# A change to a kernel

A Trainium2 kernel in Tile. Each change is traced through the code before it is run; then its result is given, and at the end why.

## The inputs

From the reference program:

~~~python
D_MODEL = 1024
BATCH = 1
SEQ = 256
DEPTH = 2
M_HEADS = 4
M_HEAD_DIM = 256
M_WIDTH = M_HEADS * M_HEAD_DIM
M_CHUNK = 128
CONV_WIDTH = 5
ATT_SLOTS = 8
ATT_HEAD_DIM = 64
ATT_PATTERNS = ((128, 1), (512, 4), (2048, 16))
N_PATTERNS = 3
ATT_HEADS = ATT_SLOTS * N_PATTERNS
ATT_WIDTH = ATT_HEADS * ATT_HEAD_DIM
ATT_OUT = ATT_SLOTS * ATT_HEAD_DIM
D_FF = -(-8 * D_MODEL // (3 * 256)) * 256
DN_ALPHA = (2 * DEPTH) ** 0.25
DN_BETA = (8 * DEPTH) ** -0.25
LN_EPS = 1e-5
NEG = -1e30
IN_SECTIONS = (2 * M_WIDTH, M_WIDTH, M_WIDTH, 4 * M_HEADS, 3 * ATT_WIDTH, 2 * D_MODEL)
N_IN = sum(IN_SECTIONS)
SSM_HEAD_DIM = 64
SSM_HEADS = D_MODEL // SSM_HEAD_DIM
SSM_WIDTH = SSM_HEADS * SSM_HEAD_DIM
SSM_GROUPS = 2
SSM_STATE = 128
SSM_CONV = 7
SSM_CHUNK = 128
ATTN_HEAD_DIM = 64
ATTN_HEADS = D_MODEL // ATTN_HEAD_DIM
ATTN_KV_HEADS = ATTN_HEADS // 4
ATTN_WIDTH = ATTN_HEADS * ATTN_HEAD_DIM
KV_WIDTH = ATTN_KV_HEADS * ATTN_HEAD_DIM
WINDOW = 128
ATTN_BLOCK = 128
def setup_inputs(seed=0):
    out = dict(first_inputs(seed))
    for name, value in second_inputs(seed + 1).items():
        if name != "x":
            out[name + "_2"] = value
    return out
def setup_inputs(seed=0):
    import zlib
    import numpy as np
    out = dict(_drawn_inputs(seed))
    spreads = {}
    factors = {'conv_w': 3.649,
     'conv_b': 64.0,
     'gn_w': 32.603,
     'b_ada': 3.549,
     'conv_b_2': 3.745,
     'attn_sink_2': 8.0,
     'ffn_conv_b_2': 8.0}
    for name, (base, spread) in spreads.items():
        noise = np.random.default_rng([zlib.crc32(name.encode()), seed]).standard_normal(out[name].shape)
        drawn = base * np.exp(spread * noise) if base else spread * noise
        out[name] = __import__('jax').numpy.asarray(drawn.astype(out[name].dtype))
    for name, factor in factors.items():
        out[name] = (out[name] * factor).astype(out[name].dtype)
    return out
~~~

## The kernel

This version passes the check below. Parts that the changes do not touch are left out, as marked.

~~~python
from contextlib import ExitStack
import numpy as np
import concourse.bass as bass
import concourse.tile as tile
from concourse import mybir
from concourse._compat import with_exitstack
F32 = mybir.dt.float32
F32R = mybir.dt.float32r
AF = mybir.ActivationFunctionType
ALU = mybir.AluOpType
AX = mybir.AxisListType
P = 128
T = 256
D = 1024
DFF = 2816
NF = DFF // P
DEPTH = 2
ALPHA = (2 * DEPTH) ** 0.25
LN_EPS = 1e-5
RMS_EPS = 1e-6
NEG = -1e30
PATTERNS = ((128, 1), (512, 4), (2048, 16))
LOOKAHEAD = 2
SHARED1 = {512: 3, 1024: 5, 2048: 14, 4096: 6}
SHARED2 = {512: 3, 1024: 4, 2048: 14, 3072: 6, 4096: 2}
C_ID, C_TU, C_TL, C_MK = 0, 128, 256, 384
N_CST = 384 + 512
SEC = {"sh1": 0, "sc1": 1, "g1": 2, "sh2": 3, "sc2": 4, "g2": 5}
def gqa_heads():
    order = []
    for base in (0, 8):
        for i in range(4):
            order += [base + i, base + 4 + i]
    return order
# ... lines 35 to 50 left out
def ffn1_chunks(l):
    out = [("w13", l, f) for f in range(NF)]
    out += [("w2", l, c) for c in range(11)]
    return out
def mixer2_chunks(l):
    out = [("z", l, 0, kh) for kh in range(2)]
    out += [("x", l, 4), ("x", l, 5), ("x", l, 0), ("k2", l), ("q2", l, 0), ("v2", l), ("x", l, 1), ("q2", l, 1),
           ("x", l, 2), ("q2", l, 2), ("x", l, 3), ("q2", l, 3)]
    out += [("z", l, 1, kh) for kh in range(2)]
    out += [("w_o2", l, c) for c in range(8)]
    return out
def ffn2_chunks(l):
    out = [("up", l, f) for f in range(NF)]
    out += [("down", l, c) for c in range(11)]
    return out
def ada_chunks(l, names):
    return [("ada", l, SEC[n], q) for n in names for q in range(4)]
def spread(main, extra, first, last):
    out = list(main[:first])
    n, m, done = last - first, len(extra), 0
    for i in range(first, last):
        out.append(main[i])
        while done < m * (i + 1 - first) // n:
            out.append(extra[done])
            done += 1
    return out + list(main[last:])
def make_plan():
    plan = ada_chunks(0, ["sc1", "sh1"])
    for l in range(DEPTH):
        plan += spread(mixer1_chunks(l), ada_chunks(l, ["g1", "sc2", "sh2"]), 20, 46)
        nxt = ada_chunks(l + 1, ["sc1", "sh1"]) if l + 1 < DEPTH else []
        plan += spread(ffn1_chunks(l), ada_chunks(l, ["g2"]) + nxt, 2, 26)
    for l in range(DEPTH):
        plan += mixer2_chunks(l) + ffn2_chunks(l)
    return plan
def w2_units(c):
    units = [(kt, hf) for hf in range(2) for kt in range(NF)]
    return units[4 * c:4 * c + 4]
def wo2_units(c):
    units = [(kt, hf) for kt in range(8, 16) for hf in range(2)]
    units += [(kt, hf) for hf in range(2) for kt in range(8)]
    return units[4 * c:4 * c + 4]
# ... lines 93 to 99 left out
    def pack(mat, kts, cols):
        a = mat.reshape(-1, P, mat.shape[-1])
        return a[kts][:, :, cols].transpose(1, 0, 2).reshape(P, -1)
    def pack2(mat, kts, cols):
        n = len(cols) // 2
        return np.concatenate([pack(mat, kts, cols[:n]), pack(mat, kts, cols[n:])], axis=1)
    def units(mat, us):
        a = mat.reshape(-1, P, 2, 512)
        return np.concatenate([a[kt, :, hf] for kt, hf in us], axis=1)
# ... lines 109 to 162 left out
    def cols(a):
        return a.reshape(DEPTH, -1, P).transpose(0, 2, 1)
    def taps(a):
        return a.reshape(DEPTH, a.shape[1], -1, P).transpose(0, 3, 2, 1).reshape(DEPTH, P, -1)
# ... lines 167 to 175 left out
    tri = np.triu(np.ones((P, P), np.float32))
# ... lines 177 to 182 left out
    for tt in range(2):
# ... lines 184 to 208 left out
def two_blocks_kernel(ctx: ExitStack, tc: tile.TileContext, a: dict, out: bass.AP, stop=None):
    nc = tc.nc
    V, S, G, PE = nc.vector, nc.scalar, nc.gpsimd, nc.tensor
    plan = make_plan()
    cp = ctx.enter_context(tc.tile_pool(name="const", bufs=1))
    wp = ctx.enter_context(tc.tile_pool(name="weights", bufs=2))
    bp = ctx.enter_context(tc.tile_pool(name="big", bufs=8))
    pools = ExitStack()
    cur = {"tp": pools.enter_context(tc.tile_pool(name="tmp1", bufs=2)), "shared": SHARED1}
    lin = ctx.enter_context(tc.tile_pool(name="lin", bufs=4, space=bass.MemoryType.PSUM))
    sm = ctx.enter_context(tc.tile_pool(name="sm", bufs=4, space=bass.MemoryType.PSUM))
    dp = ctx.enter_context(tc.tile_pool(name="dram", bufs=2, space=bass.MemoryType.DRAM))
    def big(name, dt=F32, shape=(P, 8, 256)):
        return bp.tile(list(shape), dt, tag="b8", name=name)
    def tmp(shape, name, dt=F32, bufs=None, parts=P):
        tp, shared = cur["tp"], cur["shared"]
        size = 4 * int(np.prod(shape))
        if size > 256:
            size = next(z for z in shared if z >= size)
            return tp.tile([parts] + list(shape), dt, tag=f"s{size}", name=name, bufs=shared[size])
        return tp.tile([parts] + list(shape), dt, tag=f"t{size}", name=name, bufs=8 if size < 256 else 10)
    def bank(name):
        return sm.tile([P, 512], F32, tag="sm", name=name)
    def lbank(name):
        return lin.tile([P, 512], F32, tag="lin", name=name)
    cst = cp.tile([P, N_CST], F32, name="cst")
    nc.sync.dma_start(cst, a["cst"])
    ident = cst[:, C_ID:C_ID + P]
    triU = cst[:, C_TU:C_TU + P]
    triL = cst[:, C_TL:C_TL + P]
    mk = cst[:, C_MK:C_MK + 512]
    ones = cp.tile([P, P], F32, name="ones")
    V.memset(ones, 1.0)
    mhalf = cp.tile([P, 8], F32, name="mhalf")
    V.memset(mhalf, -0.5)
    x = cp.tile([P, 2, D], F32, name="xres")
    nc.sync.dma_start(x, a["x"])
    cact = cp.tile([P, 8], F32, name="cact")
# ... lines 247 to 250 left out
    for l in range(DEPTH):
        t_ = cp.tile([P, a["pv1"].shape[2]], F32, name=f"pv1_{l}")
        nc.sync.dma_start(t_, a["pv1"][l])
        pv1.append(t_)
    for l in range(DEPTH):
        t_ = cp.tile([P, a["pv2"].shape[2]], F32, name=f"pv2_{l}")
        G.dma_start(t_, a["pv2"][l])
        pv2.append(t_)
        t_ = cp.tile([P, 96], F32, name=f"rw2_{l}")
        G.dma_start(t_, a["rows2"][l:l + 1, :].to_broadcast([P, 96]))
        rw2.append(t_)
    def rowbc(l, off, n, tag, bufs):
        t_ = tmp([n], tag)
        G.dma_start(t_, a["rows1"][l:l + 1, off:off + n].to_broadcast([P, n]))
        return t_
    tc0 = cp.tile([P, 8], F32, name="tc0")
    S.activation(tc0, cact, AF.Tanh, scale=0.5)
    V.scalar_tensor_tensor(tc0, tc0, 1.0, cact, ALU.add, ALU.mult)
    V.tensor_scalar(cact, tc0, 0.5, None, ALU.mult)
    def powm(dst, src, n):
        G.tensor_tensor(out=dst, in0=src, in1=mhalf[:, :n], op=ALU.pow)
    scrt = dp.tile([16, 512], F32, tag="scrt", name="scrt", bufs=1)
    skew = dp.tile([P, 16 * 512], F32, tag="skew", name="skew", bufs=1)
    def rel_table():
        oh = tmp([512], "oh", parts=33)
        rb = tmp([16], "relb", parts=33)
        G.dma_start(oh, a["onehot"])
        G.dma_start(rb, a["relb"])
        ps = bank("rel")
        PE.matmul(ps[0:16, :], rb, oh, start=True, stop=True)
        rt = tmp([512], "rt", parts=16)
        V.tensor_copy(rt, ps[0:16, :])
        G.dma_start(scrt, rt)
        G.dma_start(skew, scrt.rearrange("(o h) x -> o (h x)", o=1).to_broadcast([P, 16 * 512]))
# ... lines 285 to 317 left out
    def emit_load(i):
        d = plan[i]
        raw = wp.tile([P, 2048], F32, tag="raw", name="raw", bufs=3)
# ... lines 321 to 325 left out
        for j in range(2):
            src = raw[:, j * 1024:(j + 1) * 1024]
            hi = wp.tile([P, 1024], F32R, tag="hi", name="hi", bufs=5)
            lo = wp.tile([P, 1024], F32R, tag="lo", name="lo", bufs=5)
# ... lines 330 to 333 left out
    def ensure(n):
        while st["emitted"] < min(n, len(plan)):
            emit_load(st["emitted"])
            st["emitted"] += 1
    deferred = []
    def defer(n, fn):
        deferred.append([n, fn])
    def tick():
        for e in deferred:
            e[0] -= 1
        while True:
            e = next((e for e in deferred if e[0] <= 0), None)
            if e is None:
                break
            deferred.remove(e)
            e[1]()
    def flush():
        while deferred:
            tick()
    def chunk(*d):
        i = st["used"]
        while plan[i][0] == "ada":
            i += 1
        assert plan[i] == d, (plan[i], d)
        st["used"] = i + 1
        ahead, j = 0, i + 1
        while ahead < LOOKAHEAD and j < len(plan):
            ahead += plan[j][0] != "ada"
            j += 1
        ensure(j)
        return ready.pop(i)
    def mm3(outp, sh, sl, mh, ml, first, last):
        PE.matmul(outp, sh, mh, start=first, stop=False)
        PE.matmul(outp, sh, ml, start=False, stop=False)
        PE.matmul(outp, sl, mh, start=False, stop=last)
    def half_views(half, n):
        return tuple(t_.rearrange("p (k n) -> p k n", n=n) for t_ in half)
# ... lines 371 to 386 left out
        def run(k, half, tt):
            hi, lo = half_views(half, 512)
            for i in range(2):
                kt = k + i
                sl = []
                for t_ in u:
                    v = t_[:, kt, :]
                    sl.append(v.rearrange("p (i r) -> p r i", r=2)[:, tt, :] if perm else v[:, tt * P:(tt + 1) * P])
                PE.matmul(outs[tt], sl[0], hi[:, i, :], start=kt == 0, stop=False)
                PE.matmul(outs[tt], sl[0], lo[:, i, :], start=False, stop=False)
                PE.matmul(outs[tt], sl[1], hi[:, i, :], start=False, stop=kt == 7)
        parts = [(k0 + 2 * j, half) for k0, w in ws for j, half in enumerate(w)]
# ... lines 399 to 406 left out
    def lin_units(ws, u, outs, first, last):
        def run(us, half, tt):
            hi, lo = half_views(half, 512)
            for i, (kt, hf) in enumerate(us):
                acth, actl = u(kt)
                o = outs[hf, tt]
                sh, sl = acth[:, tt * P:(tt + 1) * P], actl[:, tt * P:(tt + 1) * P]
                PE.matmul(o, sh, hi[:, i, :], start=kt == first, stop=False)
                PE.matmul(o, sh, lo[:, i, :], start=False, stop=False)
                PE.matmul(o, sl, hi[:, i, :], start=False, stop=kt == last)
        parts = [(us[2 * j:2 * j + 2], half) for w, us in ws for j, half in enumerate(w)]
# ... lines 418 to 421 left out
        else:
            for us, half in parts:
                for tt in range(2):
                    run(us, half, tt)
    def transpose_to(src, dst, scale, bias, tt):
        tk = slice(tt * P, (tt + 1) * P)
        for g in range(2):
# ... lines 429 to 448 left out
    def new_u():
        uh = big("uh", F32R)
        ul = big("ul", F32R)
        return uh, ul
    def norm_stats(tt, hf, stats):
        V.bn_stats(stats[:, tt, hf, :], x[:, tt, hf * 512:(hf + 1) * 512])
    def layer_norm(stats, tt, gr=None, br=None):
        mv = tmp([2], "lnmv")
        rs = tmp([1], "lnrs")
        V.bn_aggr(mv, stats[:, tt, :, :].rearrange("p a b -> p (a b)"))
        V.tensor_scalar(rs, mv[:, 1:2], LN_EPS, None, ALU.add)
        powm(rs, rs, 1)
        if gr is None:
            V.tensor_scalar(x[:, tt, :], x[:, tt, :], mv[:, 0:1], rs, ALU.subtract, ALU.mult)
        else:
            V.scalar_tensor_tensor(x[:, tt, :], x[:, tt, :], mv[:, 0:1], gr, ALU.subtract, ALU.mult)
            V.scalar_tensor_tensor(x[:, tt, :], x[:, tt, :], rs, br, ALU.mult, ALU.add)
    def affine(l, which):
        gr = rowbc(l, 6 * D + which * 2 * D, D, "gb", 1)
        for tt in range(2):
            G.tensor_tensor(out=x[:, tt, :], in0=x[:, tt, :], in1=gr, op=ALU.mult)
        br = rowbc(l, 6 * D + which * 2 * D + D, D, "gb", 1)
        for tt in range(2):
            G.tensor_tensor(out=x[:, tt, :], in0=x[:, tt, :], in1=br, op=ALU.add)
# ... lines 473 to 485 left out
    def norm_u(stats, coef):
        u = new_u()
        with tc.high_priority():
            for tt in range(2):
                layer_norm(stats, tt)
                transpose_to(x[:, tt, :], u, *coef, tt)
        return u
    def log1p_exp_neg(xin, n, tag):
# ... lines 494 to 498 left out
        S.activation(e, e, AF.Exp, scale=-1.0)
# ... lines 500 to 507 left out
        return p
    def small_weights(src, n, tag):
        raw = tmp([8 * n], tag + "r", bufs=1)
        hi = tmp([8 * n], tag + "h", F32R, bufs=1)
        lo = tmp([8 * n], tag + "l", F32R, bufs=1)
        G.dma_start(raw, src)
        S.activation(hi, raw, AF.Copy)
        V.tensor_tensor(lo, raw, hi.bitcast(F32), ALU.subtract)
        return hi.rearrange("p (k n) -> p k n", k=8), lo.rearrange("p (k n) -> p k n", k=8)
    def small_lin(w, u, n):
        hi, lo = w
        zt = bank("smz")
        for kt in range(8):
            mm3(zt[0:n, :T], hi[:, kt, :], lo[:, kt, :], u[0][:, kt, :], u[1][:, kt, :], kt == 0, kt == 7)
        zs_ = tmp([T], "smzs", parts=n)
        V.tensor_copy(zs_, zt[0:n, :T])
        ps = bank("smt")
        for tt in range(2):
            PE.transpose(ps[:, tt * n:(tt + 1) * n], zs_[:, tt * P:(tt + 1) * P], ident[0:n, 0:n])
        return ps
    def conv_silu(ps, nt, cw, cb, ntap, ct0, dst):
        acc = tmp([nt, T], "cacc")
        m = ntap // 2
# ... lines 531 to 543 left out
        S.activation(th, acc, AF.Tanh, scale=0.5)
        V.scalar_tensor_tensor(dst, th, 1.0, acc, ALU.add, ALU.mult)
    def mixer1(l, u):
# ... lines 547 to 566 left out
        def gates_b():
            cu = bank("cum")
            for e, terms in ((0, ((triU, 0),)), (2, ((ones, 0), (triU, 2))), (3, ((triL, 3),)),
                             (1, ((ones, 3), (triL, 1)))):
                for i, (lt, s) in enumerate(terms):
                    PE.matmul(cu[:, 4 * e:4 * e + 4], lt, ls[:, 4 * s:4 * s + 4], start=i == 0,
                              stop=i == len(terms) - 1)
            V.tensor_copy(bcum, cu[:, 0:16])
            V.tensor_tensor(gg.rearrange("p (e h) -> p e h", h=4), z4[:, :, 0, :],
                            bcum.rearrange("p (e h) -> p e h", h=4), ALU.subtract)
        def gates_c():
            tr = bank("gtr")
            for tt in range(2):
                PE.transpose(tr[0:8, tt * P:(tt + 1) * P], gg[:, tt * 8:tt * 8 + 8], ident)
            gr = tmp([T], "gr8", parts=8)
            V.tensor_copy(gr, tr[0:8, :T])
            scr = dp.tile([8, T], F32, tag="scrg", name="scrg")
            G.dma_start(scr, gr)
            G.dma_start(grow, scr.rearrange("(o h) t -> o h t", o=1).to_broadcast([P, 8, T]))
# ... lines 586 to 590 left out
        def att_values(g):
            vb = [lbank("avl"), lbank("avl")]
            for kh in range(2):
                lin_mv([(4 * kh, chunk("a_v", l, g, kh))], u, vb, perm=True)
                tick()
            v = vt[:, g] if g < 2 else vt2
            for tt in range(2):
                S.activation(v[:, tt, :], vb[tt], AF.Copy)
            va.append(v)
# ... lines 600 to 602 left out
        def head(h, qT, kT, v):
            hc = (h % 2) * 256
            s = {}
            def scores():
# ... lines 607 to 611 left out
                E = tmp([2, 2, T], "mE")
# ... lines 613 to 643 left out
            def trans():
                tr = bank("mpt")
                for tt in range(2):
                    for c in range(2):
                        PE.transpose(tr[:, c * T + tt * P:c * T + (tt + 1) * P], s["p"][:, tt, c * P:(c + 1) * P],
                                     ident)
                pt = tmp([2, T], "mPT")
                S.activation(pt, tr.rearrange("p (c t) -> p c t", c=2), AF.Copy)
                s["pt"] = pt
# ... lines 653 to 672 left out
            def fin():
                tr = bank("mht")
                for c in range(2):
                    for tt in range(2):
                        PE.transpose(tr[:, c * T + tt * P:c * T + (tt + 1) * P], s["hg"][:, tt, c * P:(c + 1) * P],
                                     ident)
                for c in range(2):
                    ct = 2 * h + c
                    S.activation(ya[0][:, ct, :], tr[:, c * T:(c + 1) * T], AF.Copy, scale=gnh[:, ct:ct + 1])
                    V.scalar_tensor_tensor(ya[1][:, ct, :], tr[:, c * T:(c + 1) * T], gnh[:, ct:ct + 1],
                                           ya[0][:, ct, :].bitcast(F32), ALU.mult, ALU.subtract)
            for i, fn in enumerate((scores, trans, pv_, fin)):
                defer(1 + i, fn)
        for hp in range(2):
# ... lines 687 to 690 left out
            for tt in range(2):
                S.activation(oth[:, tt, hp * 512:(hp + 1) * 512], ob[tt], AF.Tanh, scale=0.5)
            vb = [lbank("mvl"), lbank("mvl")]
            for kh in range(2):
# ... lines 695 to 697 left out
            for tt in range(2):
                S.activation(v[:, tt, :], vb[tt], AF.Copy)
            for h in (2 * hp, 2 * hp + 1):
                qk = []
                for i, nm in enumerate(("m_q", "m_k")):
                    ps, = lin_st(chunk(nm, l, h), u)
                    t_ = tmp([2, T], nm, bufs=2)
                    conv_silu(ps, 2, conv_w, conv_b, 5, 8 * i + 2 * h, t_)
                    qk.append(t_)
                    tick()
                head(h, qk[0], qk[1], v)
                if h < 3:
                    att_values(h)
        ybt = big("yb", F32R)
        yb = (ybt[:, 0:4], ybt[:, 4:8])
        def slots(j, qk):
# ... lines 714 to 717 left out
            def score(i):
                def run():
                    h0 = 64 * i
                    for tt in range(2):
                        e = 2 * tt + i
                        b_ = tmp([512], "abias")
                        nc.sync.dma_start(b_, a["bt"][2 * j + i][:, tt, :])
                        sp = bank("as")
                        q = [qk[g][h0:h0 + 64, 0, tt * P:(tt + 1) * P] for g in range(3)]
                        PE.matmul(sp[:, 0:T], q[0], qk[0][h0:h0 + 64, 1, :], start=True, stop=True)
                        for g in (1, 2):
                            c0 = 128 + 128 * g
                            PE.matmul(sp[:, c0:c0 + P], q[g], qk[g][h0:h0 + 64, 1, tt * P:(tt + 1) * P],
                                      start=True, stop=True)
                        pt = tmp([512], "aP", bufs=4)
                        V.tensor_tensor_reduce(pt, sp, b_, -1.0, -2 * NEG, ALU.add, ALU.min,
                                               nm[:, e:e + 1])
                        S.activation(pt, pt, AF.Exp, scale=-1.0, bias=nm[:, e:e + 1], accum_out=sums[:, e:e + 1])
                        s[i, tt] = pt
                return run
            def trans():
                V.reciprocal(r, sums)
                for i in range(2):
                    for tt in range(2):
# ... lines 742 to 745 left out
                        if tt:
                            S.activation(pt, tr, AF.Copy)
                        else:
                            V.tensor_copy(pt, tr)
                        s["t", i, tt] = pt
            def pv_():
# ... lines 752 to 761 left out
                V.tensor_tensor(os_, o[:, 0:256].rearrange("p (e d) -> p e d", d=64),
                                r.rearrange("p (e o) -> p e o", o=1).to_broadcast([P, 4, 64]), ALU.mult)
                s["o"] = os_.rearrange("p e d -> p (e d)")
            def fin():
                tr = bank("aot")
                for tt in range(2):
                    PE.transpose(tr[:, tt * P:(tt + 1) * P], s["o"][:, tt * P:(tt + 1) * P], ident)
                src = tr[:, 0:T].rearrange("p (r i) -> p r i", r=2)
                dh = yb[0][:, j, :].rearrange("p (i r) -> p r i", r=2)
                dl = yb[1][:, j, :].rearrange("p (i r) -> p r i", r=2)
                S.activation(dh, src, AF.Copy)
                V.tensor_tensor(dl, src, dh.bitcast(F32), ALU.subtract)
            for n_, fn in ((1, score(0)), (2, score(1)), (3, trans), (4, pv_), (5, fin)):
                defer(n_, fn)
        for j in range(4):
            qk = [tmp([2, T], "aqk") for _ in range(3)]
            for g in range(3):
                ps, = lin_st(chunk("a_qk", l, j, g), u)
                src = ps.rearrange("p (c i r) -> p c r i", c=2, r=2)
                dst = qk[g].rearrange("p c (r i) -> p c r i", r=2)
                S.activation(dst[:, 0], src[:, 0], AF.Copy, scale=0.125)
                V.tensor_copy(dst[:, 1], src[:, 1])
                tick()
            slots(j, qk)
        gab = []
        for c in range(8):
            if c % 4 == 0:
                gab.append(big("gab", shape=(P, 4, 2, T)))
            ps, = lin_st(chunk("gab", l, c), u)
            S.activation(gab[c // 4][:, c % 4].rearrange("p x t -> p (x t)"), ps, AF.Tanh, scale=0.5)
            tick()
        flush()
        for c in range(2):
            for i, ps in enumerate(lin_st(chunk("w_b", l, c), yb, nk=4)):
                gb = gab[c][:, 2 * i:2 * i + 2, 1, :]
                V.scalar_tensor_tensor(gb, gb, 1.0, ps.rearrange("p (c t) -> p c t", c=2), ALU.add, ALU.mult)
        m = new_u()
        for c in range(4):
# ... lines 800 to 804 left out
            mh, ml = (t_[:, 2 * c:2 * c + 2, :] for t_ in m)
            S.activation(mh, ga, AF.Copy)
            V.tensor_tensor(ml, ga, mh.bitcast(F32), ALU.subtract)
        stats = tmp([2, 2, 6], "lnst")
# ... lines 809 to 814 left out
    def residual(yo, hf, gr, stats):
        c = slice(hf * 512, (hf + 1) * 512)
        with tc.high_priority():
            for tt in range(2):
                t_ = tmp([512], "rest")
                V.scalar_tensor_tensor(t_, yo[tt], 0.5, gr[:, c], ALU.mult, ALU.mult)
                V.scalar_tensor_tensor(x[:, tt, c], x[:, tt, c], ALPHA, t_, ALU.mult, ALU.add)
                norm_stats(tt, hf, stats)
    def ff_tiles():
        hs = [big("ffh", F32R) for _ in range(3)]
        ls_ = [big("ffl", F32R) for _ in range(3)]
        return lambda kt: (hs[kt // 8][:, kt % 8, :], ls_[kt // 8][:, kt % 8, :])
    def ffn_in(kind, l, u, tail):
        for f in range(NF):
            tail(f, lin_st(chunk(kind, l, f), u)[0])
    def ffn_out(kind, l, act, done):
        outs = {(hf, tt): lbank("ffo") for hf in range(2) for tt in range(2)}
        for c in range(9):
            lin_units([(chunk(kind, l, c), w2_units(c))], act, outs, 0, NF - 1)
            if c == 5:
                done(0, [outs[0, 0], outs[0, 1]])
        lin_units([(chunk(kind, l, c), w2_units(c)) for c in (9, 10)], act, outs, 0, NF - 1)
        done(1, [outs[1, 0], outs[1, 1]])
    def ffn1(l, u):
        act = ff_tiles()
        def tail(f, ps):
            th = tmp([T], "fth")
            S.activation(th, ps[:, :T], AF.Tanh, scale=0.5)
            V.scalar_tensor_tensor(th, th, 1.0, ps[:, :T], ALU.add, ALU.mult)
            gt = tmp([T], "fgt")
            V.tensor_tensor(gt, th, ps[:, T:], ALU.mult)
            fh, fl = act(f)
            S.activation(fh, gt, AF.Copy)
            V.tensor_tensor(fl, gt, fh.bitcast(F32), ALU.subtract)
        ffn_in("w13", l, u, tail)
# ... lines 850 to 853 left out
    for tt in range(2):
# ... lines 855 to 876 left out
        for tt in range(2):
# ... lines 878 to 882 left out
    cur["tp"] = ctx.enter_context(tc.tile_pool(name="tmp2", bufs=2, reuse_waits="tile"))
    cur["shared"] = SHARED2
    def rms_sum(tt, hf, ss):
        j = tmp([512], "rsq")
        S.activation(j, x[:, tt, hf * 512:(hf + 1) * 512], AF.Square, accum_out=ss[:, tt, hf:hf + 1])
    def rms_rstd(ss, tt):
        rs = tmp([1], "rrs")
        V.tensor_tensor(rs, ss[:, tt, 0:1], ss[:, tt, 1:2], ALU.add)
        V.tensor_scalar(rs, rs, 1.0 / D, RMS_EPS, ALU.mult, ALU.add)
        powm(rs, rs, 1)
        return rs
    def rms_u(ss, w):
        xn = big("xn", shape=(P, 2, D))
        u = new_u()
        with tc.high_priority():
            for tt in range(2):
                rs = rms_rstd(ss, tt)
                V.tensor_scalar(xn[:, tt, :], x[:, tt, :], rs, None, ALU.mult)
                transpose_to(xn[:, tt, :], u, w, None, tt)
        return u
    def mixer2(l, u):
        pv, rw = pv2[l], rw2[l]
        conv_w, conv_b = pv[:, 24:108], pv[:, 108:120]
        snh = tmp([8], "snh")
        V.tensor_scalar(snh, pv[:, 16:24], 0.5, None, ALU.mult)
        dtb, alog, dsk, sink = rw[:, 0:32], rw[:, 32:64], rw[:, 64:80], rw[:, 80:96]
        nsink = tmp([16], "nsink")
        V.tensor_scalar(nsink, sink, -1.0, None, ALU.mult)
        wd = small_weights(a["wdt"][l], 32, "wd")
        dps = small_lin(wd, u, 32)
        dr = tmp([2, 32], "dtr")
        V.tensor_tensor(dr, dps[:, 0:64].rearrange("p (t n) -> p t n", t=2),
                        dtb.rearrange("p (o n) -> p o n", o=1).to_broadcast([P, 2, 32]), ALU.add)
        drf = dr.rearrange("p t n -> p (t n)")
        lp = log1p_exp_neg(drf, 64, "ld")
        dt = tmp([2, 32], "dt")
        dtf = dt.rearrange("p t n -> p (t n)")
        V.scalar_tensor_tensor(dtf, drf, 0.0, lp, ALU.max, ALU.add)
        ea = tmp([32], "ea")
        S.activation(ea, alog, AF.Exp)
        adt = tmp([2, 32], "adt")
        V.scalar_tensor_tensor(adt, dt, -1.0, ea.rearrange("p (o n) -> p o n", o=1).to_broadcast([P, 2, 32]),
                               ALU.mult, ALU.mult)
        ac = tmp([2, 32], "ac")
        nac = tmp([2, 32], "nac")
        scr = dp.tile([32, T], F32, tag="scra", name="scra")
        def acum():
            cu = bank("acu")
            for tt, d, terms in ((0, 0, ((triU, 0),)), (1, 0, ((ones, 0), (triU, 1))), (1, 1, ((triL, 1),)),
                                 (0, 1, ((ones, 1), (triL, 0)))):
                o = cu[:, tt * 32 + d * 16:tt * 32 + d * 16 + 16]
                for i, (lt, s) in enumerate(terms):
                    PE.matmul(o, lt, adt[:, s, d * 16:d * 16 + 16], start=i == 0, stop=i == len(terms) - 1)
            cv = cu[:, 0:64].rearrange("p (t n) -> p t n", t=2)
            V.tensor_copy(ac, cv)
            V.tensor_scalar(nac, cv, -1.0, None, ALU.mult)
        def arows():
            tr = bank("atr")
            for tt in range(2):
                PE.transpose(tr[0:32, tt * P:(tt + 1) * P], ac[:, tt, :], ident)
            ar = tmp([T], "ar32", parts=32)
            V.tensor_copy(ar, tr[0:32, :T])
            G.dma_start(scr, ar)
        xs = big("xs", shape=(P, 2, D))
        ysb = big("ysb", shape=(P, 2, D))
        zs = big("zs", shape=(P, 2, D))
        bc = {}
        cb = {}
        mixs = []
        mixa = (big("mixah", F32R), big("mixal", F32R))
        def cb_prep(g):
            def run():
                ps = bank("cb")
                for s in range(2):
                    PE.matmul(ps[:, s * T:(s + 1) * T], bc[4][:, g, s * P:(s + 1) * P], bc[5][:, g, :],
                              start=True, stop=True)
                t_ = tmp([2, 384], "cbt", bufs=2)
                def masked(dst, src, tri):
                    V.scalar_tensor_tensor(dst, src, 0.25, tri, ALU.mult, ALU.mult)
                masked(t_[:, 0, 0:128], ps[:, 0:128], triU)
                S.activation(t_[:, 0, 128:256], ps[:, 128:256], AF.Copy, scale=0.25)
                masked(t_[:, 0, 256:384], ps[:, 384:512], triU)
                S.activation(t_[:, 1, 0:128], ps[:, 256:384], AF.Copy, scale=0.25)
                masked(t_[:, 1, 128:256], ps[:, 384:512], triL)
                masked(t_[:, 1, 256:384], ps[:, 0:128], triL)
                cb[g] = t_
            return run
        def xs_trans(i, xt):
            def run():
                tr = bank("xst")
                for tt in range(2):
                    for c in range(2):
                        PE.transpose(tr[:, tt * T + c * P:tt * T + (c + 1) * P], xt[:, c, tt * P:(tt + 1) * P], ident)
                cs = slice(i * 256, (i + 1) * 256)
                S.activation(xs[:, :, cs], tr.rearrange("p (t c) -> p t c", t=2), AF.Copy, scale=0.5)
            return run
        rows = scr.rearrange("(d h) t -> d h t", d=2)
        def ssd_quarter(i):
            s = {}
            def mats(h):
                def run():
                    hh = h % 2
                    if hh == 0:
                        rt = tmp([2, 2, T], "arow")
                        for d in range(2):
                            G.dma_start(rt[:, d], rows[d:d + 1, h:h + 2, :].to_broadcast([P, 2, T]))
                        s["rt"] = rt
                    rt = s["rt"]
                    g = h // 8
                    dd = tmp([2, 384], "sD")
                    V.tensor_scalar(dd[:, 0, 0:256], rt[:, 0, hh, :], nac[:, 0, h:h + 1], 0.0, ALU.add, ALU.min)
                    V.tensor_scalar(dd[:, 0, 256:384], rt[:, 0, hh, P:], nac[:, 1, h:h + 1], 0.0, ALU.add, ALU.min)
                    V.tensor_scalar(dd[:, 1, 0:256], rt[:, 1, hh, :], nac[:, 1, 16 + h:17 + h], 0.0, ALU.add, ALU.min)
                    V.tensor_scalar(dd[:, 1, 256:384], rt[:, 1, hh, :P], nac[:, 0, 16 + h:17 + h], 0.0, ALU.add,
                                    ALU.min)
                    S.activation(dd, dd, AF.Exp)
                    m = tmp([2, T], "sM", bufs=3)
                    t_ = tmp([2, P], "sT")
                    c = cb[g]
                    V.scalar_tensor_tensor(m[:, 0, :], dd[:, 0, 0:256], dt[:, 0, h:h + 1], c[:, 0, 0:256],
                                           ALU.mult, ALU.mult)
                    V.scalar_tensor_tensor(m[:, 1, :], dd[:, 1, 0:256], dt[:, 1, 16 + h:17 + h], c[:, 1, 0:256],
                                           ALU.mult, ALU.mult)
                    V.scalar_tensor_tensor(t_[:, 0, :], dd[:, 1, 256:384], dt[:, 0, 16 + h:17 + h], c[:, 1, 256:384],
                                           ALU.mult, ALU.mult)
                    V.scalar_tensor_tensor(t_[:, 1, :], dd[:, 0, 256:384], dt[:, 1, h:h + 1], c[:, 0, 256:384],
                                           ALU.mult, ALU.mult)
                    V.tensor_tensor(m[:, 0, :P], m[:, 0, :P], t_[:, 0, :], ALU.add)
                    V.tensor_tensor(m[:, 1, P:], m[:, 1, P:], t_[:, 1, :], ALU.add)
                    s[h] = m
                return run
            def prod(h):
                def run():
                    if h % 4 == 0:
                        s["y"] = bank("sy")
                    m = s.pop(h)
                    for tt in range(2):
                        o = s["y"][:, tt * T + (h % 4) * 64:tt * T + (h % 4) * 64 + 64]
                        for c in range(2):
                            PE.matmul(o, m[:, c, tt * P:(tt + 1) * P], xs[:, c, h * 64:(h + 1) * 64],
                                      start=c == 0, stop=c == 1)
                    if h % 4 == 3:
                        cs = slice(i * 256, (i + 1) * 256)
                        for tt in range(2):
                            V.tensor_tensor(ysb[:, tt, cs].rearrange("p (h d) -> p h d", d=64),
                                            xs[:, tt, cs].rearrange("p (h d) -> p h d", d=64),
                                            dsk[:, 4 * i:4 * i + 4].rearrange("p (h o) -> p h o", o=1)
                                            .to_broadcast([P, 4, 64]), ALU.mult)
                        V.tensor_tensor(ysb[:, :, cs], ysb[:, :, cs], s["y"].rearrange("p (t c) -> p t c", t=2),
                                        ALU.add)
                return run
            fns = [mats(4 * i)]
            for h in range(4 * i, 4 * i + 4):
                if h < 4 * i + 3:
                    fns.append(mats(h + 1))
                fns.append(prod(h))
            return fns
        def group_norm(g):
            def run():
                cs = slice(g * 512, (g + 1) * 512)
                ss = tmp([2], "gss")
                for tt in range(2):
                    V.tensor_tensor(ysb[:, tt, cs], ysb[:, tt, cs], zs[:, tt, cs], ALU.mult)
                    j = tmp([512], "rest")
                    S.activation(j, ysb[:, tt, cs], AF.Square, accum_out=ss[:, tt:tt + 1])
                V.tensor_scalar(ss, ss, 0.25 / 512, RMS_EPS, ALU.mult, ALU.add)
                powm(ss, ss, 2)
                for tt in range(2):
                    V.tensor_scalar(ysb[:, tt, cs], ysb[:, tt, cs], ss[:, tt:tt + 1], None, ALU.mult)
            return run
        def group_trans(g):
            def run():
                for ct in range(4 * g, 4 * g + 4):
                    ps = bank("gtr2")
                    for tt in range(2):
                        PE.transpose(ps[:, tt * P:(tt + 1) * P], ysb[:, tt, ct * P:(ct + 1) * P], ident)
                    hi, lo = (t_[:, ct, :] for t_ in mixs)
                    S.activation(hi, ps[:, :T], AF.Copy, scale=snh[:, ct:ct + 1])
                    V.scalar_tensor_tensor(lo, ps[:, :T], snh[:, ct:ct + 1], hi.bitcast(F32), ALU.mult, ALU.subtract)
            return run
        kk = tmp([2, T], "m_q")
        vv = tmp([2, 256], "m_k")
        qts = {}
        def attn(c):
            s = {}
            wts = {}
            def load(i):
                def run():
                    wts[i] = tmp([2, 384], "wtab")
                    src = bass.AP(tensor=skew.tensor, offset=skew.offset + (4 * c + 2 * i) * 512 + 127,
                                  ap=[[16 * 512 - 1, P], [512, 2], [1, 384]])
                    nc.sync.dma_start(wts[i], src)
                return run
            nm = tmp([8], "qnm")
# ... lines 1077 to 1079 left out
            def score(i):
                def run():
                    hd = 4 * c + i
                    h0 = 64 * (i % 2)
                    kt = c // 2
                    sp = bank("qs")
                    pt = tmp([2, T], "qP", bufs=4)
                    for tt in range(2):
                        PE.matmul(sp[:, tt * T:(tt + 1) * T], qt[h0:h0 + 64, i // 2, tt * P:(tt + 1) * P],
                                  kk[h0:h0 + 64, kt, :], start=True, stop=True)
                    for tt in range(2):
                        e = 2 * i + tt
                        w0 = 128 - 128 * tt
                        V.tensor_tensor_reduce(pt[:, tt, :], sp[:, tt * T:(tt + 1) * T], wts[i // 2][:, i % 2, w0:w0 + 256], -1.0,
                                               nsink[:, hd:hd + 1], ALU.add, ALU.min, nm[:, e:e + 1])
                        S.activation(pt[:, tt, :], pt[:, tt, :], AF.Exp, scale=-1.0, bias=nm[:, e:e + 1],
                                     accum_out=sums[:, e:e + 1])
                    s[i] = pt
                return run
            def trans(i):
                def run():
                    tr = bank("qtr")
                    for tt in range(2):
                        for k in range(2):
                            PE.transpose(tr[:, k * T + tt * P:k * T + (tt + 1) * P], s[i][:, tt, k * P:(k + 1) * P],
                                         ident)
                    pt = tmp([2, T], "qPT", bufs=4)
                    if i % 2:
                        S.activation(pt, tr.rearrange("p (k t) -> p k t", k=2), AF.Copy)
                    else:
                        V.tensor_copy(pt, tr.rearrange("p (k t) -> p k t", k=2))
                    s["t", i] = pt
                return run
            def pv_():
# ... lines 1114 to 1121 left out
                V.tensor_tensor(es, nm.rearrange("p (i t) -> p i t", t=2),
                                sink[:, 4 * c:4 * c + 4].rearrange("p (i o) -> p i o", o=1).to_broadcast([P, 4, 2]),
                                ALU.add)
                S.activation(es, es, AF.Exp)
                V.tensor_tensor(r, es.rearrange("p i t -> p (i t)"), sums, ALU.add)
                V.reciprocal(r, r)
                os_ = tmp([2, 4, 64], "qos")
                for tt in range(2):
                    V.tensor_tensor(os_[:, tt], o[:, tt * 256:(tt + 1) * 256].rearrange("p (i d) -> p i d", d=64),
                                    r.rearrange("p (i t) -> p t i", t=2)[:, tt, :].rearrange("p (i o) -> p i o", o=1)
                                    .to_broadcast([P, 4, 64]), ALU.mult)
                s["o"] = os_
            def fin():
                tr = bank("qot")
                for i in range(2):
                    for tt in range(2):
                        PE.transpose(tr[:, i * T + tt * P:i * T + (tt + 1) * P],
                                     s["o"][:, tt, 2 * i:2 * i + 2, :].rearrange("p i d -> p (i d)"), ident)
                src = tr.rearrange("p (i t) -> p i t", i=2)
                hi, lo = (t_[:, 2 * c:2 * c + 2, :] for t_ in mixa)
                S.activation(hi, src, AF.Copy)
                V.tensor_tensor(lo, src, hi.bitcast(F32), ALU.subtract)
            return [load(0), score(0), load(1), score(1), trans(0), score(2), trans(1), score(3), trans(2), trans(3), pv_, fin]
        xbc = {}
        def x_tail(i, ps):
            xt = tmp([2, T], "xbc" if i < 4 else f"xbc{i}")
            conv_silu(ps, 2, conv_w, conv_b, 7, 2 * i, xt)
            if i >= 4:
                bc[i] = xt
            else:
                queue.insert(0, xs_trans(i, xt))
                queue.extend(ssd_quarter(i))
        def q_tail(c, ps):
            qt = tmp([2, T], "q2t")
            S.activation(qt, ps.rearrange("p (c t) -> p c t", c=2), AF.Copy, scale=0.125)
            qts[c] = qt
        queue = []
        aqueue = []
        def pump(n, m=0):
            for _ in range(n):
                if queue:
                    queue.pop(0)()
            for _ in range(m):
                if aqueue:
                    aqueue.pop(0)()
        def do_z(hf):
            zb = [lbank("zl"), lbank("zl")]
            if hf == 0:
                lin_mv([(4 * kh, chunk("z", l, hf, kh)) for kh in range(2)], u, zb)
            else:
                for kh in range(2):
                    lin_mv([(4 * kh, chunk("z", l, hf, kh))], u, zb)
                    pump(2, 4)
            for tt in range(2):
                t_ = tmp([512], "rest")
                S.activation(t_, zb[tt], AF.Tanh, scale=0.5)
                V.scalar_tensor_tensor(zs[:, tt, hf * 512:(hf + 1) * 512], t_, 1.0, zb[tt], ALU.add, ALU.mult)
        def st(kind, *d):
            return lin_st(chunk(kind, l, *d), u)[0]
# ... lines 1181 to 1186 left out
        ps = st("x", 0)
# ... lines 1188 to 1190 left out
        ps = st("k2")
        S.activation(kk, ps.rearrange("p (c t) -> p c t", c=2), AF.Copy)
        pump(3)
        q_tail(0, st("q2", 0))
# ... lines 1195 to 1197 left out
        for tt in range(2):
            o = vb[:, tt * 256:(tt + 1) * 256]
            for j, half in enumerate(w):
                hi, lo = half_views(half, 256)
                for i in range(4):
# ... lines 1203 to 1206 left out
                    PE.matmul(o, sl, hi[:, i, :], start=False, stop=kt == 7)
        S.activation(vv, vb.rearrange("p (t c) -> p t c", t=2), AF.Copy)
        aqueue.extend(attn(0))
        pump(2, 4)
# ... lines 1211 to 1216 left out
        do_z(1)
        mixs += [big("mixsh", F32R), big("mixsl", F32R)]
        pump(0, len(aqueue))
        outs = {(hf, tt): lbank("wo2") for hf in range(2) for tt in range(2)}
        act = lambda kt: tuple(t_[:, kt % 8, :] for t_ in (mixs if kt < 8 else mixa))
        group_norm(0)()
        group_trans(0)()
        for c in range(4):
            lin_units([(chunk("w_o2", l, c), wo2_units(c))], act, outs, 8, 7)
            pump(-(-len(queue) // (4 - c)))
        group_norm(1)()
        group_trans(1)()
        ss = tmp([2, 2], "rss")
        def add(hf):
            with tc.high_priority():
                for tt in range(2):
                    xc = x[:, tt, hf * 512:(hf + 1) * 512]
                    V.tensor_tensor(xc, xc, outs[hf, tt], ALU.add)
                    rms_sum(tt, hf, ss)
# ... lines 1236 to 1241 left out
    def ffn2(l, u):
# ... lines 1243 to 1245 left out
        def tail(f, ps):
            acc = tmp([T], "fgt")
            g0 = ps[:, :T]
            S.activation(acc, g0, AF.Identity, scale=cw[:, 3 * f + 1:3 * f + 2], bias=cb_[:, f:f + 1])
            V.scalar_tensor_tensor(acc[:, 1:], g0[:, :T - 1], cw[:, 3 * f:3 * f + 1], acc[:, 1:], ALU.mult, ALU.add)
            V.scalar_tensor_tensor(acc[:, :T - 1], g0[:, 1:], cw[:, 3 * f + 2:3 * f + 3], acc[:, :T - 1],
                                   ALU.mult, ALU.add)
            th = tmp([T], "fth")
            S.activation(th, acc, AF.Tanh, scale=0.5)
            V.scalar_tensor_tensor(th, th, 1.0, acc, ALU.add, ALU.mult)
            gt = tmp([T], "fgu")
            V.tensor_tensor(gt, th, ps[:, T:], ALU.mult)
            fh, fl = act(f)
            S.activation(fh, gt, AF.Copy)
            V.tensor_tensor(fl, gt, fh.bitcast(F32), ALU.subtract)
        ffn_in("up", l, u, tail)
        ss = tmp([2, 2], "rss")
        def done(hf, yo):
            with tc.high_priority():
                for tt in range(2):
                    xc = x[:, tt, hf * 512:(hf + 1) * 512]
                    V.scalar_tensor_tensor(xc, yo[tt], 0.5, xc, ALU.mult, ALU.add)
                    rms_sum(tt, hf, ss)
# ... lines 1269 to 1271 left out
    for tt in range(2):
# ... lines 1273 to 1284 left out
    for tt in range(2):
        V.scalar_tensor_tensor(x[:, tt, :], x[:, tt, :], rms_rstd(ss, tt), fw, ALU.mult, ALU.mult)
        nc.sync.dma_start(out[tt * P:(tt + 1) * P, :], x[:, tt, :])
def kernel(**inputs):
# ... lines 1289 to 1293 left out
    for name, arr in host.items():
        arrays[f"in_{name}_dram"] = arr
        aps[name] = nc.dram_tensor(f"in_{name}_dram", arr.shape, mybir.dt.from_np(arr.dtype),
                                   kind="ExternalInput").ap()
    o = nc.dram_tensor("out_0_dram", (T, D), F32, kind="ExternalOutput").ap()
# ... lines 1299 to 1303 left out
~~~

## The check

Each version is built for the chip and then run in the instruction-level simulator with its race detector on. The run must end, and the outputs must be finite and agree with the reference within bounds. A version can fail by a data race, a semaphore race, a deadlock, NaN or inf, wrong values, a read of memory that it has not written, or a refusal by the build. The simulator fills memory that was never written with NaN and refuses most reads of bytes that still belong to an earlier tile. Tile gives a tile its slot at its first write; tiles of one tag take their slots in the order in which the code first writes them, while other ready work may be reordered; a deadlock over slots is found when the kernel is built.

## Change 1, to the kernel above

~~~diff
--- before.py
+++ after.py
@@ -943,7 +943,6 @@
             ar = tmp([T], "ar32", parts=32)
             V.tensor_copy(ar, tr[0:32, :T])
             G.dma_start(scr, ar)
-        xs = big("xs", shape=(P, 2, D))
         ysb = big("ysb", shape=(P, 2, D))
         zs = big("zs", shape=(P, 2, D))
         bc = {}
@@ -959,12 +958,10 @@
                 t_ = tmp([2, 384], "cbt", bufs=2)
                 def masked(dst, src, tri):
                     V.scalar_tensor_tensor(dst, src, 0.25, tri, ALU.mult, ALU.mult)
-                masked(t_[:, 0, 0:128], ps[:, 0:128], triU)
-                S.activation(t_[:, 0, 128:256], ps[:, 128:256], AF.Copy, scale=0.25)
-                masked(t_[:, 0, 256:384], ps[:, 384:512], triU)
-                S.activation(t_[:, 1, 0:128], ps[:, 256:384], AF.Copy, scale=0.25)
-                masked(t_[:, 1, 128:256], ps[:, 384:512], triL)
-                masked(t_[:, 1, 256:384], ps[:, 0:128], triL)
+                for d, tri in ((0, triU), (1, triL)):
+                    S.activation(t_[:, d, 0:128], ps[:, 128 * (d + 1):128 * (d + 2)], AF.Copy, scale=0.25)
+                    masked(t_[:, d, 128:256], ps[:, 0:128], tri)
+                    masked(t_[:, d, 256:384], ps[:, 384:512], tri)
                 cb[g] = t_
             return run
         def xs_trans(i, xt):
@@ -973,9 +970,24 @@
                 for tt in range(2):
                     for c in range(2):
                         PE.transpose(tr[:, tt * T + c * P:tt * T + (c + 1) * P], xt[:, c, tt * P:(tt + 1) * P], ident)
-                cs = slice(i * 256, (i + 1) * 256)
-                S.activation(xs[:, :, cs], tr.rearrange("p (t c) -> p t c", t=2), AF.Copy, scale=0.5)
+                xq = tmp([2, 256], "xq")
+                S.activation(xq, tr.rearrange("p (t c) -> p t c", t=2), AF.Copy, scale=0.5)
+                if i % 2 == 0:
+                    xds[i // 2] = big("xd", shape=(P, 2, 2, 2, 256))
+                xd = xds[i // 2][:, i % 2]
+                for d in range(2):
+                    for tt in range(2):
+                        w_ = dt[:, tt, 16 * d + 4 * i:16 * d + 4 * i + 4].rearrange("p (h o) -> p h o", o=1)
+                        V.tensor_tensor(xd[:, d, tt].rearrange("p (h d) -> p h d", d=64),
+                                        xq[:, tt].rearrange("p (h d) -> p h d", d=64), w_.to_broadcast([P, 4, 64]),
+                                        ALU.mult)
+                for tt in range(2):
+                    G.tensor_tensor(out=ysb[:, tt, i * 256:(i + 1) * 256].rearrange("p (h d) -> p h d", d=64),
+                                    in0=xq[:, tt].rearrange("p (h d) -> p h d", d=64),
+                                    in1=dsk[:, 4 * i:4 * i + 4].rearrange("p (h o) -> p h o", o=1)
+                                    .to_broadcast([P, 4, 64]), op=ALU.mult)
             return run
+        xds = {}
         rows = scr.rearrange("(d h) t -> d h t", d=2)
         def ssd_quarter(i):
             s = {}
@@ -989,45 +1001,31 @@
                         s["rt"] = rt
                     rt = s["rt"]
                     g = h // 8
-                    dd = tmp([2, 384], "sD")
-                    V.tensor_scalar(dd[:, 0, 0:256], rt[:, 0, hh, :], nac[:, 0, h:h + 1], 0.0, ALU.add, ALU.min)
-                    V.tensor_scalar(dd[:, 0, 256:384], rt[:, 0, hh, P:], nac[:, 1, h:h + 1], 0.0, ALU.add, ALU.min)
-                    V.tensor_scalar(dd[:, 1, 0:256], rt[:, 1, hh, :], nac[:, 1, 16 + h:17 + h], 0.0, ALU.add, ALU.min)
-                    V.tensor_scalar(dd[:, 1, 256:384], rt[:, 1, hh, :P], nac[:, 0, 16 + h:17 + h], 0.0, ALU.add,
-                                    ALU.min)
-                    S.activation(dd, dd, AF.Exp)
-                    m = tmp([2, T], "sM", bufs=3)
-                    t_ = tmp([2, P], "sT")
-                    c = cb[g]
-                    V.scalar_tensor_tensor(m[:, 0, :], dd[:, 0, 0:256], dt[:, 0, h:h + 1], c[:, 0, 0:256],
-                                           ALU.mult, ALU.mult)
-                    V.scalar_tensor_tensor(m[:, 1, :], dd[:, 1, 0:256], dt[:, 1, 16 + h:17 + h], c[:, 1, 0:256],
-                                           ALU.mult, ALU.mult)
-                    V.scalar_tensor_tensor(t_[:, 0, :], dd[:, 1, 256:384], dt[:, 0, 16 + h:17 + h], c[:, 1, 256:384],
-                                           ALU.mult, ALU.mult)
-                    V.scalar_tensor_tensor(t_[:, 1, :], dd[:, 0, 256:384], dt[:, 1, h:h + 1], c[:, 0, 256:384],
-                                           ALU.mult, ALU.mult)
-                    V.tensor_tensor(m[:, 0, :P], m[:, 0, :P], t_[:, 0, :], ALU.add)
-                    V.tensor_tensor(m[:, 1, P:], m[:, 1, P:], t_[:, 1, :], ALU.add)
+                    m = tmp([2, 384], "sM")
+                    for d in range(2):
+                        col = slice(16 * d + h, 16 * d + h + 1)
+                        S.activation(m[:, d, 0:P], rt[:, d, hh, (1 - d) * P:(2 - d) * P], AF.Exp, bias=nac[:, d, col])
+                        for tt in range(2):
+                            S.activation(m[:, d, (1 + tt) * P:(2 + tt) * P], rt[:, d, hh, tt * P:(tt + 1) * P],
+                                         AF.Relu, scale=-1.0, bias=ac[:, tt, col])
+                    S.activation(m[:, :, P:], m[:, :, P:], AF.Exp, scale=-1.0)
+                    V.tensor_tensor(m, m, cb[g], ALU.mult)
                     s[h] = m
                 return run
             def prod(h):
                 def run():
                     if h % 4 == 0:
                         s["y"] = bank("sy")
-                    m = s.pop(h)
+                    m, xd = s.pop(h), xds[i // 2][:, i % 2]
                     for tt in range(2):
                         o = s["y"][:, tt * T + (h % 4) * 64:tt * T + (h % 4) * 64 + 64]
-                        for c in range(2):
-                            PE.matmul(o, m[:, c, tt * P:(tt + 1) * P], xs[:, c, h * 64:(h + 1) * 64],
-                                      start=c == 0, stop=c == 1)
+                        parts = [(m[:, d, (1 + tt) * P:(2 + tt) * P], xd[:, d, tt]) for d in range(2)]
+                        parts.append((m[:, 1 - tt, 0:P], xd[:, 1 - tt, 1 - tt]))
+                        for k, (lt, xv) in enumerate(parts):
+                            PE.matmul(o, lt, xv[:, (h % 4) * 64:(h % 4) * 64 + 64], start=k == 0,
+                                      stop=k == len(parts) - 1)
                     if h % 4 == 3:
                         cs = slice(i * 256, (i + 1) * 256)
-                        for tt in range(2):
-                            V.tensor_tensor(ysb[:, tt, cs].rearrange("p (h d) -> p h d", d=64),
-                                            xs[:, tt, cs].rearrange("p (h d) -> p h d", d=64),
-                                            dsk[:, 4 * i:4 * i + 4].rearrange("p (h o) -> p h o", o=1)
-                                            .to_broadcast([P, 4, 64]), ALU.mult)
                         V.tensor_tensor(ysb[:, :, cs], ysb[:, :, cs], s["y"].rearrange("p (t c) -> p t c", t=2),
                                         ALU.add)
                 return run
~~~

### Trace

1. Hunks, in order.
 a. `xs = big("xs", ...)` goes: one `b8` tile fewer.
 b. `cb_prep`: the six writes of `cbt` become three per `d`, with a new column layout.
 c. `xs_trans`: adds `xq` (2048 bytes, tag `s2048`), `xd` (tag `b8`, one per two quarters), four V multiplies by `dt`, and two G multiplies into `ysb`.
 d. `xds = {}` is added.
 e. `mats`: `dd`, `t_` and the old `m` go. The new `m` is [2, 384], which is 3072 bytes, tag `s3072`. S performs the decays from `rt`, `nac` and now `ac`; V multiplies by `cb[g]`.
 f. `prod`: three matmuls per target tile instead of two, and the skip term is removed.

2. Layout of `cbt`. `ps[:, s*T:(s+1)*T]` holds sources of tile s on partitions and targets along the row. So 0:128 is (s0,t0), 128:256 is (s0,t1), 256:384 is (s1,t0), and 384:512 is (s1,t1). For d=0 the new code puts (s0,t1) in 0:128, (s0,t0)·triU in 128:256 and (s1,t1)·triU in 256:384. For d=1 it puts `ps[:, 256:384]`, which is (s1,t0), then both diagonal blocks with triL. All 768 columns are written, every one with factor 0.25. These are the six blocks of the old code in another order.

3. Do the decays match those blocks? For d=0, `m[:, 0, 0:P]` reads `rt[:, 0, hh, 128:256]` with `nac[:, 0, h]`: targets in tile 1, sources in tile 0, forward. For d=1 it reads `rt[:, 1, hh, 0:128]` with `nac[:, 1, 16+h]`: targets in tile 0, sources in tile 1, backward. The diagonal blocks use tile tt for both, `Relu(ac[s] - row[t])`, then `Exp` with scale -1. That equals exp(min(row[t]-ac[s], 0)), the old clamp.

4. The clamp is gone from the cross blocks. Can exp overflow there? `adt` is -dt·exp(alog), so it is not positive. Forward, `ac` of tile 1 is the whole sum of tile 0 plus more, so row[t]-ac[s] is at most rounding above 0. Backward, tile 0 takes `(ones, 1), (triL, 0)`, again more negative than tile 1. The argument is at most about 0, and no inf arises. The diagonal blocks, where the unmasked sign does flip, keep their clamp through Relu, so no inf·0 appears at the masks.

5. Matmul terms. tt=0: `m[:,0,128:256]` with `xd[:,0,0]`, `m[:,1,128:256]` with `xd[:,1,0]`, and `m[:,1,0:128]` with `xd[:,1,1]`. tt=1: `m[:,0,256:384]` with `xd[:,0,1]`, `m[:,1,256:384]` with `xd[:,1,1]`, and `m[:,0,0:128]` with `xd[:,0,0]`. Each source tile and direction agrees with step 3. `xd[:, d, tt]` has weight `dt[:, tt, 16*d + 4*i + k]` in its k-th 64 columns, where the old code multiplied `m` rows by the same `dt`. The head slice `(h % 4) * 64` picks k = h-4i. The scale 0.5 stays on `xq`, so products and skip term have their old factors.

6. PSUM flags. Each `o` has start at k=0 and stop at k=2 with its matmuls consecutive. The Trainium skill's PSUM page says a starting matmul clears written-bits for the whole bank in its quadrants but not the data; the groups in `sy` that came before are already closed, so their sums stay. The bank is read after h%4==3, through `V.tensor_tensor(ysb..., s["y"]...)`, with one PSUM operand.

7. Is `xd` written before `prod` reads it? `x_tail` does `queue.insert(0, xs_trans(i, xt))` and then extends with the quarter, so `xs_trans(i)` pops first. i=0 creates `xds[0]` and i=2 creates `xds[1]`; i=1 and i=3 use the same tiles' second halves. If i=1 were inserted before i=0 popped, `xds[0]` would be missing. After `x` 0 comes `pump(3)` before `x` 1 is reached, and the front item is popped. For 2 then 3, only even-to-odd order matters; the pumps between those calls lie in left-out lines, so that is not settled by print. `prod` reads only its own `i % 2` half.

8. `ysb` is now first written by G: for quarter i, both tt, columns i*256 to (i+1)*256. The later add reads exactly these. Its operands `xq` and `dsk` are in SBUF, so GpSimd's lack of PSUM access is respected. G's multiply and V's add touch the same tile, and the tile framework orders them by a tracked dependency. No explicit wait was removed.

9. Slots of `b8`, eight of 8192 bytes. `xd` is 2·2·2·256·4 = 8192, an exact fit. At `xs_trans(2)` the live tiles are `uh`, `ul`, `ysb`, `zs`, `mixah`, `mixal`, `xd0`: seven, and `xd1` is the eighth. `xn` ended with its transposes. Do `mixsh` and `mixsl` then fit? They are first written in `group_trans(0)`, after `do_z(1)`, the last reader of `u`. Without `u` six remain at most, plus two is eight. That needs nothing from code after the request, so no cycle arises.

10. Slots of `s3072`, six. `tmp` ignores `bufs=` above 256 bytes, so `SHARED2[3072] = 6` governs. Long-lived: `cb[0]`, `cb[1]`. `wtab`: load(0), score(0), load(1), score(1) gives two at most, and the next `attn` loads after score(3). `m`: `mats(h+1)` precedes `prod(h)`, giving two. The peak is 2+2+2 = 6. At `mats(h+1)` the others are at most 2+2+1 = 5; at load(1) they are 2+1+2 = 5. A slot is free each time, with none to spare at load(1).

11. Slots of `s2048`, fourteen: the old `sM`, up to two live, left; `xq` lives only inside `xs_trans`. Demand at any point does not exceed the former one. `s4096`: `rt` still serves two heads, then ends.

12. `ac` lives longer now, through all `mats`. It is [2, 32], tag `t256` with ten slots. Visible takers are `dr`, `dt`, `adt`, `ac`, `nac`, plus the helper's partly left-out ones. All are requested at the start of a mixer, and nothing printed asks for 256 bytes while `mats` run. The next layer's requests come after the last `mats` of this one. `acum` writes `ac` before `nac`, and `arows` reads it before the `rt` rows can exist.

13. Operands. `ac[:, tt, col]` and `nac[:, d, col]` are [P, 1] biases. `m[:, :, P:]` is [P, 2, 256], in place on identical elements. `m` and `cb[g]` are both [P, 2, 384]. The matmul writes 128×64 from 128 contracted rows, all float32. Nothing printed still names `xs`, and the removed `sT` and `sD` took no tag that others lose. Pool sizes do not grow.

14. Weighing. No fault was found. The riskiest points are the full counts, eight of eight in `b8` and six of six in `s3072`, closed by `u` ending at `do_z(1)` and by `fns.append(mats(h + 1))` holding only two `m`. The unclamped cross exponents are closed by the sign of `adt`. Remaining doubt sits in left-out pumps and temporaries. The forecast is that the version passes.

Verdict before the run: it passes the check (chance of passing: 88 in 100).

### Result

The version passed the check.

## Why change 1 passed

A near version produced NaN or inf:

~~~text
NonfiniteError: dt.float32@arow_12214_set+256:[[1024, 128], [1, 256]]_acted has 4270 nonfinite elements, 13.031005859375%
~~~

From that version to this one (the hunks that bear on the fault; 2 others are left out):

~~~diff
--- before.py
+++ after.py
@@ -1005,9 +1003,12 @@
                     g = h // 8
                     m = tmp([2, 384], "sM")
-                    for d, o, n, src in ((0, 0, 256, 0), (0, 256, 128, 1), (1, 0, 256, 1), (1, 256, 128, 0)):
-                        t0 = 0 if n == 256 else 128 * (1 - d)
-                        S.activation(m[:, d, o:o + n], rt[:, d, hh, t0:t0 + n], AF.Exp,
-                                     bias=nac[:, src, 16 * d + h:16 * d + h + 1])
-                    V.scalar_tensor_tensor(m, m, 1.0, cb[g], ALU.min, ALU.mult)
+                    for d in range(2):
+                        col = slice(16 * d + h, 16 * d + h + 1)
+                        S.activation(m[:, d, 0:P], rt[:, d, hh, (1 - d) * P:(2 - d) * P], AF.Exp, bias=nac[:, d, col])
+                        for tt in range(2):
+                            S.activation(m[:, d, (1 + tt) * P:(2 + tt) * P], rt[:, d, hh, tt * P:(tt + 1) * P],
+                                         AF.Relu, scale=-1.0, bias=ac[:, tt, col])
+                    S.activation(m[:, :, P:], m[:, :, P:], AF.Exp, scale=-1.0)
+                    V.tensor_tensor(m, m, cb[g], ALU.mult)
                     s[h] = m
                 return run
~~~

The place most likely to break was the exponent on the diagonal blocks. There the tile holds all pairs, masked ones included, and where the target precedes the source (forward) `row[t]-ac[s]` is positive and can be large.

The near version fed that straight to `AF.Exp` with `bias=nac[...]` and clamped only afterwards with `ALU.min`. Its message names `arow` at `+256` with 256 columns: in `[2, 2, T]` that is d=0, hh=1, so the full-width forward call with n=256. 4270 of 128·256 = 32768 elements is 13.03%. The overflow is in the activation's result, before `min` or the mask. That the bad elements lie in the diagonal half is likely; the message does not split them.

This version computes `AF.Relu, scale=-1.0, bias=ac[:, tt, col]` and then `Exp` with `scale=-1.0`, so the diagonal exponent is never above 0. The cross blocks keep a bare `Exp`, and it is safe there: `adt` is not positive, so every valid cross pair has an exponent of at most rounding above 0.

The rule, from the message, is that a nonfinite intermediate fails even if a later instruction would bound it. Whether the near version gives finite outputs on the chip is not run. The original kernel was protected by `ALU.add, ALU.min` before `Exp`.

The trace in hindsight. The forecast was right. Step 4 decided it, with step 3: it separated the cross blocks, whose exponent sign is fixed, from the diagonal blocks, which need Relu before Exp. One sentence is false: step 11 says that the `s2048` demand at no point exceeds the former one, but at `xs_trans(0)` no `mats` has run, so the old code held no `sM` there, while the new code holds one `xq`. The other steps stand. Recounted: `xd` 2·2·2·256·4 = 8192 bytes, `m` 2·384·4 = 3072 bytes, `b8` eight live of eight, `s3072` at most six of six. Steps 7 and 12 rested partly on left-out lines (the pumps between `x` 2 and `x` 3, the temporaries of `log1p_exp_neg`), and step 10 took its `wtab` and `m` counts without every pump in print. The pass settles that neither the order of `xds` nor the slots broke the build or the run here.

To carry over. When a clamp before an exponential is moved or dropped, check the sign of the exponent block by block, masked entries included: a mask or `min` applied after `Exp` comes too late for this check.
